# A change to a kernel

A Trainium2 kernel in raw Bass. Each change is traced through the code before it is run; then its result is given, and at the end why.

## The inputs

From the reference program:

~~~python
D_MODEL = 1024
BATCH = 1
SEQ = 256
DEPTH = 2
N_MIXERS = 4
N_PER_MIXER = tuple((DEPTH - m + N_MIXERS - 1) // N_MIXERS for m in range(N_MIXERS))
PLE_DIM = 256
ROPE_THETA = 10000.0
EPS = 1e-6
Q_BLOCK = 128
D_FF = (-((-8 * D_MODEL) // 3) + 255) // 256 * 256
GLA_HEADS = 4
GLA_DK = D_MODEL // 2
GLA_DV = D_MODEL
GLA_HK = GLA_DK // GLA_HEADS
GLA_HV = GLA_DV // GLA_HEADS
GLA_RANK = 16
GLA_TAU = 16.0
GLA_CHUNK = 64
GLA_IN = 2 * GLA_DK + 2 * GLA_DV + 2 * GLA_RANK
DIFF_HEAD_DIM = 64
DIFF_HEADS = D_MODEL // (2 * DIFF_HEAD_DIM)
DIFF_IN = 3 * D_MODEL
SSD_D_INNER = 2 * D_MODEL
SSD_HEAD_DIM = 64
SSD_HEADS = SSD_D_INNER // SSD_HEAD_DIM
SSD_GROUPS = 8
SSD_STATE = 128
SSD_CONV = 5
SSD_CHUNK = 128
SSD_CONV_DIM = SSD_D_INNER + 2 * SSD_GROUPS * SSD_STATE
SSD_IN = SSD_D_INNER + SSD_CONV_DIM + 2 * SSD_HEADS
DIL_PAIRS = ((128, 1), (512, 4), (2048, 16))
DIL_GROUPS = len(DIL_PAIRS)
DIL_HEADS = 16
DIL_HEAD_DIM = 64
DIL_WIDTH = DIL_HEADS * DIL_HEAD_DIM
def setup_inputs(seed=0):
    out = dict(first_inputs(seed))
    for name, value in second_inputs(seed + 1).items():
        if name != "x":
            out[name + "_2"] = value
    return out
def setup_inputs(seed=0):
    import zlib
    import numpy as np
    out = dict(_drawn_inputs(seed))
    spreads = {}
    factors = {'ple_norm': 4.369,
     'gla_b_gate_f': 8.0,
     'gla_b_gate_b': 8.0,
     'diff_lam_q1': 4.683,
     'diff_lam_k1': 6.922,
     'diff_lam_q2': 3.745,
     'diff_lam_k2': 6.36,
     'norm_g_2': 4.069,
     'q_norm_g_2': 8.0,
     'k_norm_g_2': 8.0}
    for name, (base, spread) in spreads.items():
        noise = np.random.default_rng([zlib.crc32(name.encode()), seed]).standard_normal(out[name].shape)
        drawn = base * np.exp(spread * noise) if base else spread * noise
        out[name] = jnp.asarray(drawn.astype(out[name].dtype))
    for name, factor in factors.items():
        out[name] = (out[name] * factor).astype(out[name].dtype)
    return out
~~~

## The kernel

This version passes the check below. Parts that the changes do not touch are left out, as marked.

~~~python
import math
from contextlib import ExitStack
import numpy as np
import concourse.bass as bass
from concourse import mybir
from concourse.alu_op_type import AluOpType as ALU
F32 = mybir.dt.float32
F32R = mybir.dt.float32r
U32 = mybir.dt.uint32
ACT = mybir.ActivationFunctionType
AXX = mybir.AxisListType.X
P = 128
SEQ, D = 256, 1024
TT = SEQ // P
KT = D // P
NW = 512
# ... lines 17 to 21 left out
HALF = D // 2
B = 32
MB_DIRECT = 8
GLA_H, GLA_HK, GLA_HV, GLA_C, GLA_R = 4, 128, 256, 64, 16
GLA_K = GLA_H * GLA_HK
DF_H, DF_HD = 8, 64
LAMBDA_INIT = 0.8 - 0.6 * math.exp(-0.3)
MB_H, MB_HD = 16, 64
CONV_K = 3
IN, OUT = KT // 2, [KT // 4] * 4
LAYER = [IN] * FT + [FKT // 2] * 2 + [IN, 1] * 2
TILES = [1] + [IN] * 6 + OUT + LAYER
GLA_IN, GLA_OUT, FFN_IN0 = 0, 7, 11
FFN_OUT0 = FFN_IN0 + FT
PLE0 = FFN_OUT0 + 2
DF_IN = PLE0 + 4
TILES += [IN] * 6 + OUT + LAYER
DF_OUT = DF_IN + 6
FFN_IN1 = DF_OUT + 4
FFN_OUT1 = FFN_IN1 + FT
PLE1 = FFN_OUT1 + 2
CV_IN = PLE1 + 4
TILES += [IN] * 8 + [IN] * 2
CV_OUT = CV_IN + 8
MB_IN = CV_OUT + 2
TILES += [IN] * 8 + OUT
MB_OUT = MB_IN + 8
END = [0]
for _n in TILES:
    END.append(END[-1] + _n)
UNITS = END[-1]
Z_COLS = 2 * GLA_R * KT
RAW, RING = 4, 8
Z_AT = 4
# ... lines 56 to 61 stand in the diff
def plan(first, tiles, steps, ends_first=False):
    base = END[first]
    found = [(base + u, 1, n, step, arg) for u, row in steps.items() for n, (step, arg) in enumerate(row)]
    found += [(END[first + t + 1], 0 if ends_first else 2, 0, "tile", t) for t in range(tiles)]
    return [(u, step, arg) for u, _, _, step, arg in sorted(found, key=lambda x: x[:3])]
GLA_ORDER = {
    "pe": (
        (4, "zT", 0), (5, "z4", 0), (7, "gates", 0), (11, "cumulate", 0), (11, "cumulate", 1), (14, "scores", 0),
        (17, "scores", 1), (17, "cross", 0), (17, "cross", 1), (18, "out", 0), (18, "out", 1), (22, "out", 2),
        (22, "out", 3), (23, "half", 0), (27, "half", 1),),
    "act": (
        (6, "expabs", 0), (7, "ln", 0), (9, "cumulate", 0), (10, "cumulate", 1), (13, "tile", 3), (17, "cross", 0),
        (17, "cross", 1), (18, "out", 0), (18, "tile", 4), (19, "out", 1), (21, "tile", 5), (23, "out", 2),
        (24, "out", 3), (25, "half", 0), (26, "tile", 6), (27, "half", 1),),
    "dve": (
        (4, "zT", 0), (4, "tile", 1), (5, "z4", 0), (5, "gates", 0), (7, "ln", 0), (9, "tile", 2),
        (10, "cumulate", 0), (11, "cumulate", 1), (13, "far", 0), (15, "scores", 0), (16, "far", 1),
        (16, "scores", 1), (19, "y", 0), (22, "y", 1), (24, "half", 0), (26, "y", 2), (26, "y", 3),
        (27, "half", 1),),
}
DF_ORDER = {
    "pe": (
        (1, "second", 0), (8, "qkT", 0), (11, "qkT", 1), (12, "qkT", 2), (13, "scores", 0), (13, "qkT", 3),
        (13, "scores", 1), (16, "scores", 2), (16, "aT", 0), (17, "qkT", 4), (18, "aT", 1), (18, "scores", 3),
        (19, "qkT", 5), (20, "qkT", 6), (20, "qkT", 7), (20, "scores", 4), (20, "aT", 2), (21, "scores", 5),
        (21, "av", 0), (21, "aT", 3), (21, "av", 1), (21, "scores", 6), (22, "scores", 7), (22, "aT", 4),
        (24, "pair", 0), (24, "av", 2), (24, "av", 3), (25, "aT", 5), (25, "av", 4), (25, "aT", 6), (25, "av", 5),
        (25, "aT", 7), (26, "pair", 1), (26, "av", 6), (26, "av", 7), (27, "pair", 2), (28, "pair", 3),),
    "act": (
        (4, "tile", 0), (8, "tile", 1), (9, "qkT", 0), (12, "qkT", 1), (12, "tile", 2), (12, "qkT", 2),
        (13, "qkT", 3), (14, "scores", 0), (15, "scores", 1), (16, "tile", 3), (16, "aT", 0), (16, "scores", 2),
        (17, "qkT", 4), (17, "aT", 1), (18, "scores", 3), (18, "qkT", 5), (19, "qkT", 6), (19, "qkT", 7),
        (20, "tile", 4), (20, "scores", 4), (20, "aT", 2), (20, "scores", 5), (20, "aT", 3), (21, "av", 1),
        (21, "scores", 6), (21, "aT", 4), (24, "scores", 7), (24, "pair", 0), (24, "tile", 5), (24, "av", 3),
        (24, "aT", 5), (25, "aT", 6), (26, "av", 5), (26, "aT", 7), (26, "pair", 1), (27, "av", 7), (28, "pair", 2),
        (28, "pair", 3),),
    "dve": (
# ... lines 99 to 103 left out
        (22, "soft", 6), (23, "pair", 0), (23, "osums", 1), (23, "soft", 7), (24, "norm", 1), (25, "osums", 2),
        (25, "pair", 1), (26, "norm", 2), (27, "osums", 3), (27, "norm", 3), (27, "pair", 2), (28, "pair", 3),),
# ... lines 106 to 148 left out
T_BANKS = (4, 5, 6, 7)
# ... lines 150 to 155 left out
class Count:
    def __init__(self, sem):
        self.sem, self.value, self.turn, self.rate = sem, {}, None, {}
# ... lines 159 to 161 left out
    def wait(self, eng, name, value):
        if self.turn is not None:
            eng.wait_ge(self.sem(name), self.turn * self.rate[name] + value)
        elif value > 0:
            eng.wait_ge(self.sem(name), value)
    def enter(self, turn, rate):
        self.turn, self.rate, self.before = turn, rate, dict(self.value)
    def leave(self, turns):
# ... lines 170 to 173 left out
        self.turn = None
def build(nc, stream, x, p, cols_d, rows_d, consts_d, wgate_d, out):
    ctx = ExitStack()
    with ctx:
# ... lines 178 to 180 left out
        def sem(name):
            if name not in sems:
                sems[name] = ctx.enter_context(nc.semaphore(name))
            return sems[name]
        bank = [ctx.enter_context(nc.psum_tensor(f"bank{b}", [P, NW], F32)) for b in range(8)]
        raw = sb("raw", [P, RAW, 2 * NW])
        whi = sb("whi", [P, RING, 2 * NW], F32R)
        wlo = sb("wlo", [P, RING, 2 * NW], F32R)
# ... lines 189 to 318 left out
        def _(sp):
# ... lines 320 to 332 left out
            SOURCE = list(range(UNITS))
            for tile in (GLA_OUT, DF_OUT, MB_OUT):
                n = END[tile]
                SOURCE[n + 1], SOURCE[n + 2] = n + 2, n + 1
            for tile in PAIRED:
                for n, (t, k) in enumerate(PAIR_ORDER):
                    SOURCE[END[tile] + n] = END[tile] + (KT // 2) * t + k
            SOURCE[END[CV_OUT] + 3], SOURCE[END[CV_OUT] + 4] = END[CV_OUT] + 4, END[CV_OUT] + 3
            def fetch(lo, hi):
                for n in range(lo, hi):
                    sp.wait_ge(sem("w_lo"), n - RAW + 1)
                    sp.dma_start(raw[:, n % RAW, :], stream[SOURCE[n]]).then_inc(sem(f"raw{n % RAW}"), 16)
            def upto(lo, hi):
                first, last = -(-lo // RAW), hi // RAW
                if last <= first:
                    fetch(lo, hi)
                    return
                fetch(lo, first * RAW)
                with sp.Fori(first, last) as i:
                    for u in range(RAW):
                        sp.wait_ge(sem("w_lo"), i * RAW + (u - RAW + 1))
                        sp.dma_start(raw[:, u, :], stream[i * RAW + u]).then_inc(sem(f"raw{u}"), 16)
                fetch(last * RAW, hi)
            def middle(n, tin):
                for t in range(FT):
# ... lines 358 to 367 left out
                    c.wait(sp, f"ffn_out{par}", c.value[f"ffn_out{par}"])
# ... lines 369 to 419 left out
            for n, (out_tile, tin) in enumerate(((GLA_OUT, FFN_IN0), (DF_OUT, FFN_IN1))):
                upto(done, END[out_tile])
                done = END[out_tile]
                done = second_blocks(2 * n, tin)
                fetch(done, done_at(tin) + 10)
                middle(n, tin)
                done = END[tin + FT] + 14
                done = half_blocks(n, tin + FT)
                done = gate_blocks(n, tin + FT + 2)
            done = second_blocks(4, CV_IN)
            fetch(done, done_at(CV_IN) + 10)
            for t in range(7):
                par, at = t % 2, done_at(CV_IN + t) + 10
                sp.wait_ge(sem("cv_blk"), t + 1)
                sp.dma_start(cv_dram[t], cblk[:, par, :]).then_inc(sem(f"cv_out{par}"), 16)
                fetch(at, at + 1)
                sp.wait_ge(sem(f"cv_out{par}"), 16 * (t // 2 + 1))
                if t >= 2:
                    sp.wait_ge(sem("cv_lhs"), t - 1)
                sp.dma_start(cland[:, par, :, :], cv_dram[t].rearrange("q n -> (q n)")
                             .rearrange("(i p w) -> p i w", i=P // B, p=P)).then_inc(sem(f"cv_land{par}"), 16)
                fetch(at + 1, done_at(CV_IN + t + 1) + 10)
            done = END[CV_IN + 8] + 10
            upto(done, END[MB_IN])
            done = max(done, END[MB_IN])
            done = second_blocks(5, MB_IN)
            for u, step, hd in mb_order("sp"):
                fetch(done, min(u + 10, UNITS))
                done = max(done, min(u + 10, UNITS))
                if step == "out":
                    sp.wait_ge(sem("mb_blk"), hd + 1)
                    sp.dma_start(mb_dram[hd], mblk[:, hd % 2, :]).then_inc(sem(f"mb_out{hd % 2}"), 16)
                elif step == "in":
                    sp.wait_ge(sem(f"mb_out{hd % 2}"), 16 * (hd // 2 + 1))
                    if hd >= 4:
                        sp.wait_ge(sem("mb_av"), hd // 2 - 1)
                    sp.dma_start(mpT[:, hd % 4, :].rearrange("p (i w) -> p i w", i=P // B),
# ... lines 457 to 468 stand in the diff
            def step(ins):
                ins.then_inc(sem("pool_step"), 1)
                c.wait(pool, "pool_step", c.up("pool_step"))
            def power(src, mean, dst, n, scale, eps=EPS):
                step(nc.gpsimd.tensor_scalar(mean, src, scale, eps, ALU.mult, ALU.add))
                return nc.gpsimd.tensor_tensor(dst, mean, neg_half[:, 0:n], ALU.pow)
            def row_norm(j):
                pool.wait_ge(sem("stats"), 4 * (j + 1))
                step(nc.gpsimd.tensor_tensor(ms[:, j, 0, :], stats[:, j, 0, :], stats[:, j, 1, :], ALU.add))
                power(ms[:, j, 0, :], ms[:, j, 1, :], rstd[:, j, :], TT, 1.0 / D).then_inc(sem("rstd"), 1)
            nc.gpsimd.memset(neg_half[:, :], -0.5).then_inc(sem("pool_step"), 1)
            c.wait(pool, "pool_step", c.up("pool_step"))
            row_norm(0)
            for hd in range(GLA_H):
                pool.wait_ge(sem("gla_sq"), TT * (hd + 1))
                both = slice(hd, TT * GLA_H, GLA_H)
                power(oss[:, 0, both], oss[:, 1, both], oss[:, 2, both], TT, 1.0 / GLA_HV)\
                    .then_inc(sem("gla_rstd"), 1)
            for j in (1, 2, 3):
                row_norm(j)
            def head_power(m, k, ss, dst, sig_ss, signal):
                pool.wait_ge(sem(sig_ss), TT * m + k + 1)
                nc.gpsimd.tensor_tensor(dst, ss[:, 0, k * 8:(k + 1) * 8], neg_half[:, 0:8], ALU.pow)\
                    .then_inc(sem(signal), 1)
            def df_onorm(n):
                pool.wait_ge(sem("df_oss"), n + 1)
                nc.gpsimd.tensor_tensor(dss[:, 2, 4 * n:4 * n + 4], dss[:, 1, 4 * n:4 * n + 4], neg_half[:, 0:4], ALU.pow)\
                    .then_inc(sem("df_orstd"), 1)
            for _, what, arg in df_order("pool"):
                if what == "sums":
                    for k in range(TT):
                        at = slice(k * 8, (k + 1) * 8)
                        dst = dqr[:, arg // 3, at] if arg in (0, 3) else dss[:, 2, at]
                        head_power(arg, k, dss, dst, "df_ss", "df_rstd")
# ... lines 503 to 510 left out
        def _(act):
# ... lines 512 to 514 left out
            def split_to(end):
                for u in range(pos[0], min(end, UNITS)):
                    c.wait(act, f"raw{u % RAW}", 16 * (u // RAW + 1))
                    if u >= RING:
                        c.wait(act, "w_used", u - RING + 1)
                    if u == 0:
                        A(wz[:, :, 0, :], raw[:, 0, 0:Z_COLS].rearrange("p (k n) -> p k n", k=KT), ACT.Copy)\
                            .then_inc(sem("w_hi"), 1)
                        continue
                    A(whi[:, u % RING, :], raw[:, u % RAW, :], ACT.Copy).then_inc(sem("w_hi"), 1)
                pos[0] = max(pos[0], min(end, UNITS))
            def lhs_hi(dst, gain, banks, kt0=None):
                kt0 = 2 * (banks[0] - T_BANKS[0]) if kt0 is None else kt0
                for n, b in enumerate(banks):
                    c.wait(act, "lhs_filled", c.up("lhs_filled"))
                    kt = kt0 + 2 * n
# ... lines 531 to 552 left out
            def squares(j, half):
                if j:
                    act.wait_ge(sem("h_new"), 4 * (j - 1) + 2 * (half + 1))
                for t in range(TT):
                    square(j, half, t)
            def square(j, half, t):
                c.wait(act, "stats", c.value.get("stats", 0))
                A(junk[:, :], h[:, t, half * HALF:(half + 1) * HALF], ACT.Square,
# ... lines 561 to 570 left out
            def evacuate(tile, j, dst, width, signal, func=ACT.Copy, scale=None):
                act.wait_ge(sem("rstd"), j + 1)
                c.wait(act, "w_used", done_at(tile))
# ... lines 574 to 587 left out
            A(whi[:, 1, 0:NW], raw[:, 1, 0:NW], ACT.Copy).then_inc(sem("w_hi_first"), 1)
            act.wait_ge(sem("raw1"), 16)
            A(whi[:, 1, NW:], raw[:, 1, NW:], ACT.Copy).then_inc(sem("w_hi"), 1)
# ... lines 591 to 606 left out
            for u, step, arg in gla_order("act"):
# ... lines 608 to 618 left out
                elif step == "cumulate":
                    for g in (2 * arg, 2 * arg + 1):
# ... lines 621 to 624 left out
                        for e, sign in enumerate((1.0, -1.0)):
# ... lines 626 to 630 left out
                elif step == "out":
                    act.wait_ge(sem("gla_head"), arg + 1)
                    for t in range(TT):
                        c.wait(act, "gla_sq", c.value.get("gla_sq", 0))
# ... lines 635 to 639 left out
            def ffn(n, src):
# ... lines 641 to 643 left out
                def tile(t):
                    split_to(done_at(t) + AHEAD)
                    c.wait(act, "w_used", done_at(t))
# ... lines 647 to 654 left out
                with act.Fori(0, turns) as i:
                    c.enter(i, {"w_used": 8, "w_hi": 8, "ffn_silu": 4, **{f"raw{r}": 32 for r in range(RAW)}})
# ... lines 657 to 680 left out
                for half in range(2):
                    t = tple + 2 * half
                    split_to(END[t + 1] + AHEAD - 2 * half)
                    c.wait(act, "w_used", END[t + 1])
# ... lines 685 to 706 left out
            def df_tile(t):
# ... lines 708 to 711 left out
                c.wait(act, "w_used", done_at(DF_IN + t))
# ... lines 713 to 756 left out
            for u, step, arg in df_order("act"):
# ... lines 758 to 768 left out
                elif step == "pair":
                    lhs_hi(X, lambda kt: cols[:, C_DF:C_DF + 1], (DF_Y_BANK[arg],), 2 * arg)
            ffn(1, Y)
            def conv_tile(t):
                split_to(done_at(t) + (3 if t == CV_IN else AHEAD))
                c.wait(act, "w_used", done_at(t))
# ... lines 775 to 783 left out
            with act.Fori(0, 2) as i:
                c.enter(i, {"w_used": 8, "w_hi": 8, "cv_act": 4, **{f"raw{r}": 32 for r in range(RAW)}})
# ... lines 786 to 791 left out
            def mb_tile(t):
                m = MB_QK.index(t) if t in MB_QK else None
                if m is not None:
                    act.wait_ge(sem("rstd"), 8)
                    c.wait(act, "w_used", done_at(MB_IN + t))
# ... lines 797 to 811 left out
            def mb_exp(hd):
# ... lines 813 to 817 left out
                for q in range(TT):
                    lo, hi = (0, P) if q == 0 else (P, 3 * P)
                    A(mp[:, hd % 4, lo:hi], ms2[:, hd % 2, lo:hi], ACT.Exp, bias=mstat[:, hd % 2, 2 + q:3 + q],
# ... lines 821 to 855 left out
            split_to(UNITS)
        @block.vector
        def _(dve):
# ... lines 859 to 861 left out
            def split_to(end):
                for u in range(pos[0], min(end, UNITS)):
                    c.wait(dve, "w_hi", u + 1)
                    if u == 0:
                        V.tensor_tensor(wz[:, :, 1, :], raw[:, 0, 0:Z_COLS].rearrange("p (k n) -> p k n", k=KT),
                                        wz[:, :, 0, :].bitcast(F32), ALU.subtract).then_inc(sem("w_lo"), 1)
                        continue
                    V.tensor_tensor(wlo[:, u % RING, :], raw[:, u % RAW, :],
                                    whi[:, u % RING, :].bitcast(F32), ALU.subtract).then_inc(sem("w_lo"), 1)
                pos[0] = max(pos[0], min(end, UNITS))
            def lhs_lo(dst, gain, banks, kt0=None):
                kt0 = 2 * (banks[0] - T_BANKS[0]) if kt0 is None else kt0
                for n, b in enumerate(banks):
                    c.wait(dve, "lhs_hi", c.up("lhs_hi"))
                    kt = kt0 + 2 * n
                    if gain is None:
                        V.tensor_tensor(dst[1][:, kt:kt + 2, :], bank[b][:, :].rearrange("p (k s) -> p k s", k=2),
                                        dst[0][:, kt:kt + 2, :].bitcast(F32), ALU.subtract)\
                            .then_inc(sem("lhs"), 1)
                        continue
# ... lines 882 to 885 left out
                    last.then_inc(sem("lhs"), 1)
            def norm_gain(j):
                return lambda kt: cols[:, C_NORM + j * KT + kt:C_NORM + j * KT + kt + 1]
            def residual(tile, half, end=None):
                end = END[tile + 1] if end is None else end
                split_to(end + AHEAD - 2)
                c.wait(dve, "w_used", end)
                for t in range(TT):
                    V.tensor_tensor(h[:, t, half * HALF:(half + 1) * HALF], h[:, t, half * HALF:(half + 1) * HALF],
                                    bank[2 * (tile % 2) + t][:, :], ALU.add).then_inc(sem("h_new"), 1)
            def second_blk(news):
                for q in range(2):
                    for t in range(TT):
                        if q == 0:
                            dve.wait_ge(sem("h_new"), news + t + 1)
                        at = slice(HALF + q * 2 * P, HALF + (q + 1) * 2 * P)
# ... lines 902 to 904 left out
            def second_lo(j, dst, r, base):
                split_to(base + 8)
                for q in range(2):
                    for k in range(2):
                        kt = 4 + 2 * q + k
                        dve.wait_ge(sem("g_hi"), 4 * r + 2 * q + k + 1)
                        for t in range(TT):
                            at = slice(t * P, (t + 1) * P)
                            part = sland[:, q, :, :].rearrange("p i (k t b) -> p k t i b", k=2, t=TT)[:, k, t]
                            last = V.scalar_tensor_tensor(dst[1][:, kt, at].rearrange("p (i b) -> p i b", b=B), part,
# ... lines 915 to 932 left out
            for part in (0, 32):
                for d in range(2):
                    V.tensor_copy(spread[part:part + 32, d * 64:(d + 1) * 64].rearrange("p (t n) -> p t n", t=TT)[:, :, 0:GLA_R],
                                  ident[part:part + 32, part + d * GLA_R:part + (d + 1) * GLA_R].unsqueeze(1)
# ... lines 937 to 998 left out
            for u, step, arg in gla_order("dve"):
# ... lines 1000 to 1012 left out
                elif step == "tile":
                    dve.wait_ge(sem("gla_zT"), 1)
                    dve.wait_ge(sem("w_used"), done_at(GLA_IN + arg))
# ... lines 1016 to 1051 left out
            def ffn(n, src):
                tin, tout, tple = layer(n)
                j = 3 * n + 1
                def product(t):
                    split_to(done_at(t) + AHEAD)
                    for k in range(TT):
                        c.wait(dve, "ffn_silu", c.up("ffn_silu"))
# ... lines 1059 to 1065 left out
                def blocks(t):
                    par = (t - tin) % 2
                    c.wait(dve, f"ffn_out{par}", c.value.get(f"ffn_out{par}", 0))
                    c.wait(dve, "ffn_mid", c.value["ffn_mid"])
# ... lines 1070 to 1079 left out
                def parts(t, kt, at):
# ... lines 1081 to 1085 left out
                    c.wait(dve, f"ffn_land{par}", c.up(f"ffn_land{par}", 16))
                    V.tensor_scalar(rows_of(0), src_ap, 1.0, None, ALU.mult).then_inc(sem("ffn_hi"), 1)
                    c.wait(dve, "ffn_hi", c.up("ffn_hi"))
# ... lines 1089 to 1097 left out
                with dve.Fori(0, turns) as i:
                    c.enter(i, {"w_hi": 8, "w_lo": 8, "ffn_silu": 4, "ffn_mid": 4, "ffn_hi": 2, "ffn_lhs": 2,
# ... lines 1100 to 1117 left out
                for t in range(TT):
                    dve.wait_ge(sem("h_new"), 12 * n + 4 + t + 1)
                    V.transpose(hblk[:, :].rearrange("p (f k t b) -> p t f k b", f=P // B, t=TT, b=B)[:, t],
                                h[:, t, 0:HALF].rearrange("p (k b f) -> p f k b", b=B, f=P // B)).then_inc(sem("h_blk"), 1)
# ... lines 1122 to 1135 left out
                for half in range(2):
# ... lines 1137 to 1139 left out
                    c.wait(dve, "w_used", END[t + 2])
# ... lines 1141 to 1143 left out
                    for k in range(TT):
                        dve.wait_ge(sem("ple_gated"), TT * (2 * n + half) + k + 1)
                        V.tensor_tensor(h[:, k, half * HALF:(half + 1) * HALF], h[:, k, half * HALF:(half + 1) * HALF],
                                        gated[:, k, :], ALU.add).then_inc(sem("h_new"), 1)
                        if half == 0:
                            dve.wait_ge(sem("h_new"), 12 * n + 8 + k + 1)
                            V.transpose(gblk[:, k, :].rearrange("p (f k b) -> p f k b", f=P // B, b=B),
                                        h[:, k, 0:HALF].rearrange("p (k b f) -> p f k b", b=B, f=P // B))\
# ... lines 1152 to 1176 left out
            for w in range(2):
                for m in range(2):
                    g = rows[:, (R_GQ, R_GK)[w] + m * DF_HD:(R_GQ, R_GK)[w] + (m + 1) * DF_HD]
                    lo, hi = m * DF_HD, (m + 1) * DF_HD
                    by = (1.0, DF_HD ** 0.5)[w]
                    V.scalar_tensor_tensor(rot[:, w, 0, :, lo:hi], cos, by, g.unsqueeze(1).to_broadcast([P, TT, DF_HD]),
                                           ALU.mult, ALU.mult)
                    V.scalar_tensor_tensor(rot[:, w, 1, :, lo:lo + HD2], sin[:, :, 0:HD2], by,
                                           g[:, HD2:DF_HD].unsqueeze(1).to_broadcast([P, TT, HD2]), ALU.mult, ALU.mult)
                    V.scalar_tensor_tensor(rot[:, w, 1, :, lo + HD2:hi], sin[:, :, HD2:DF_HD], by,
# ... lines 1187 to 1193 left out
            V.tensor_reduce(lam[:, 0:2], do[:, 0, 0:2 * DF_HD].rearrange("p (a e) -> p a e", a=2), AXX, ALU.add)\
                .then_inc(sem("df_lam"), 1)
            def head_sums(t, sq, ss, sig_sq, sig_ss, sig_rstd):
                for k in range(TT):
# ... lines 1198 to 1200 left out
                    V.tensor_reduce(ss[:, 0, k * 8:(k + 1) * 8], sq[:, k, :, :], AXX, ALU.add).then_inc(sem(sig_ss), 1)
# ... lines 1202 to 1207 left out
            def df_rope(t, k):
                w = (0, 1, 1, 0)[t]
                for k in (k,):
# ... lines 1211 to 1226 left out
                    V.tensor_tensor(xt, xt, dm2[:, k, :], ALU.add).then_inc(sem("df_rope"), 1)
# ... lines 1228 to 1245 left out
            def df_soft(hd):
# ... lines 1247 to 1253 left out
                for q in range(TT):
                    V.scalar_tensor_tensor(DF_P[hd][:, 0, q, :], DF_P[hd][:, 1, q, :], stt[:, q:q + 1],
                                           DF_P[hd][:, 0, q, :], ALU.mult, ALU.add).then_inc(sem("df_a"), 1)
            def df_osums(n):
                dve.wait_ge(sem("df_osq"), n + 1)
                V.tensor_reduce(dss[:, 1, 4 * n:4 * n + 4].rearrange("p (q a) -> p q a", q=TT),
                                osq[:, :, 2 * (n % 2):2 * (n % 2) + 2, :], AXX, ALU.add).then_inc(sem("df_oss"), 1)
# ... lines 1261 to 1270 left out
            for u, step, arg in df_order("dve"):
# ... lines 1272 to 1287 left out
                elif step == "pair":
# ... lines 1289 to 1292 left out
            def conv_product(t):
                split_to(done_at(t) + (3 if t == CV_IN else AHEAD))
                for k in range(TT):
                    c.wait(dve, "cv_act", c.up("cv_act"))
# ... lines 1297 to 1302 left out
            def conv_blocks(t):
                par = (t - CV_IN) % 2
                c.wait(dve, f"cv_out{par}", c.value.get(f"cv_out{par}", 0))
                c.wait(dve, "cv_prod", c.value["cv_prod"])
# ... lines 1307 to 1309 left out
            def conv_parts(t, blk, at, last=False):
                par = (t - CV_IN) % 2
                split_to(at + AHEAD)
                if last:
                    dve.wait_ge(sem("cv_T_filled"), 1)
                    part = [bank[T_BANKS[par]][:, m * SEQ:(m + 1) * SEQ].rearrange("p (t i b) -> p t i b", t=TT, b=B)
                            for m in range(2)]
                else:
                    c.wait(dve, f"cv_land{par}", c.up(f"cv_land{par}", 16))
                    part = [cland[:, par, :, :].rearrange("p i (m t b) -> p m t i b", m=2, t=TT)[:, m] for m in range(2)]
                def tap(k):
                    return cols[:, bass.ds(blk * CONV_K + (C_CONV + k), 1)]
                def step(ins):
                    ins.then_inc(sem("cv_step"), 1)
                    c.wait(dve, "cv_step", c.up("cv_step"))
                step(V.tensor_copy(cu[:, par, CONV_K - 1:].rearrange("p (t i b) -> p t i b", t=TT, b=B), part[0]))
                step(V.tensor_scalar(cc[:, 0, :], cu[:, par, 0:SEQ], tap(0), None, ALU.mult))
                step(V.scalar_tensor_tensor(cc[:, 1, :], cu[:, par, 1:SEQ + 1], tap(1), cc[:, 0, :],
                                            ALU.mult, ALU.add))
                step(V.scalar_tensor_tensor(cc[:, 2, :], cu[:, par, 2:SEQ + 2], tap(2), cc[:, 1, :],
                                            ALU.mult, ALU.add))
                step(V.tensor_tensor(*(cc[:, n, :].rearrange("p (t i b) -> p t i b", t=TT, b=B) for n in (3, 2)), part[1],
# ... lines 1332 to 1342 left out
            with dve.Fori(0, 2) as i:
                c.enter(i, {"w_hi": 8, "w_lo": 8, "cv_act": 4, "cv_prod": 4, "cv_step": 12, "cv_lhs": 2,
# ... lines 1345 to 1364 left out
            def mb_max(hd):
# ... lines 1366 to 1369 left out
                V.scalar_tensor_tensor(ms2[:, hd % 2, 0:3 * P], consts[:, K_DIST:K_DIST + 3 * P], slope,
                                       bank[4 + hd % 2][:, 0:3 * P], ALU.mult, ALU.add)\
# ... lines 1372 to 1391 left out
                V.tensor_tensor(z4, z4, mrec[:, :, 4 * g:4 * g + 4].unsqueeze(3).to_broadcast([P, TT, 4, MB_HD]),
                                ALU.mult).then_inc(sem("mb_zn"), 1)
            def mb_y(g):
                dve.wait_ge(sem("mb_zT_filled"), g + 1)
                if g < MB_GROUPS - 1:
                    dve.wait_ge(sem("mb_oT"), g + 1)
                else:
                    dve.wait_ge(sem("mb_av"), MB_PAIRS)
                    dve.wait_ge(sem("mb_zT"), 1)
                for k in range(2):
                    at = slice(k * SEQ, (k + 1) * SEQ)
                    oT, zT_ = (moT[:, 2 * g + k, :], bank[4 + g % 2][:, at]) if g < MB_GROUPS - 1 \
                        else (bank[7][:, at], mzT[:, at])
                    V.tensor_tensor(moT[:, 2 * g + k, :], oT, zT_, ALU.mult).then_inc(sem("mb_y"), 1)
            def mb_ylo(g):
                for k in (2 * g, 2 * g + 1):
                    dve.wait_ge(sem("mb_yhi"), k + 1)
                    V.tensor_tensor(Y[1][:, k, :], moT[:, k, :], Y[0][:, k, :].bitcast(F32), ALU.subtract)\
                        .then_inc(sem("mb_lhs"), 1)
            for u, step, arg in mb_order("dve"):
                split_to(u + AHEAD)
                if step == "sums":
                    head_sums(arg, msq65, mss, "mb_sq", "mb_ss", "mb_rstd")
                elif step == "unit":
                    dve.wait_ge(sem("mb_in"), TT * (MB_QK[arg] + 1))
                    head_unit(arg, arg, mtok, mss, "mb_rstd", "mb_unit", 1 + arg % 2)
                elif step == "max":
                    mb_max(arg)
                elif step == "blk":
                    mb_blocks(arg)
                elif step == "zn":
                    mb_zn(arg)
                elif step == "y":
                    mb_y(arg)
                elif step == "ylo":
# ... lines 1427 to 1436 stand in the diff
            T = nc.tensor
            free = {}
            def claim(b):
                if b in free:
                    c.wait(pe, *free[b])
            UPPER = {"lhs": ("lhs_hi", 1), "mb_lhs": ("mb_yhi", 1), "cv_lhs": ("cv_step", 6), "ffn_lhs": ("ffn_hi", 1)}
            def product(tile, lhs, signal, kt0=0, need=None, hooks=(), beside=None, part=None,
                        only=None, at=None, turned=False, inside=None):
                pair = 2 * (tile % 2)
                hooks = dict(hooks)
                n = TILES[tile]
                for k in range(n) if only is None else (only,):
                    u = END[tile] + k if at is None else at
                    if beside is not None:
                        beside(u)
                    if k in hooks:
                        hooks[k]()
                    if k == 0 and part != 1:
                        claim(pair)
                        claim(pair + 1)
                    fresh = None if need is None else need[kt0 // 2 + k]
                    upper = None if fresh is None else fresh[2] if len(fresh) == 3 else \
                        (UPPER[fresh[0]][0], UPPER[fresh[0]][1] * fresh[1]) if fresh[0] in UPPER else None
                    if u == 1:
                        pe.wait_ge(sem("x_first"), 1)
                        pe.wait_ge(sem("w_hi_first"), 1)
                    elif upper is not None:
                        c.wait(pe, *upper)
                    elif fresh is not None:
                        c.wait(pe, *fresh)
                    if u != 1:
                        c.wait(pe, "w_hi", u + 1)
                    terms = ((0, whi), (0, wlo), (1, whi))
# ... lines 1470 to 1481 stand in the diff
                        kt = kt0 + 2 * k + kk
                        last = T.matmul(bank[pair + t][:, :],
# ... lines 1484 to 1497 stand in the diff
                        inside(u)
                    if i == 2 and upper is not None:
                        c.wait(pe, *fresh[:2])
                    if i == 1:
                        c.wait(pe, "w_lo", u + 1)
                    for kk in range(2):
                        if u == 1 and i == 0 and kk == 1:
                            c.wait(pe, *upper)
                            c.wait(pe, "w_hi", 2)
                        for hd in range(GLA_H):
                            last = T.matmul(bank[pair + hd // 2][:, hd % 2 * SEQ:(hd % 2 + 1) * SEQ],
                                            w[:, u % RING, kk * NW + hd * P:kk * NW + (hd + 1) * P], lhs[a][:, kt + kk, :],
                                            start=k == kk == i == hd % 2 == 0, stop=k == n - 1 and kk == 1 and i == 1,
                                            skip_group_check=True)
                last.then_inc(sem("w_used"), 1)
            def lhs_T(src, banks, kt0=None):
                need = []
                kt0 = 2 * (banks[0] - T_BANKS[0]) if kt0 is None else kt0
                for n, b in enumerate(banks):
                    claim(b)
                    for k in range(2):
                        for t in range(TT):
                            kt = kt0 + 2 * n + k
                            last = T.transpose(bank[b][:, k * SEQ + t * P:k * SEQ + (t + 1) * P],
                                               src[:, t, kt * P:(kt + 1) * P], ident)
                    last.then_inc(sem("lhs_filled"), 1)
                    free[b] = ("lhs", c.up("lhs"))
                    need.append(free[b])
                return need
            def second_need(r):
                return [("g_lhs", 2 * r + q + 1, ("g_hi", 4 * r + 2 * q + 2)) for q in range(2)]
            def first_tiles(tile, lhs, signal, need, beside=None):
                for n, (t, k) in enumerate(PAIR_ORDER):
                    product(tile + t, lhs, signal if k == 3 else None, need=need if t == 0 else None,
                            beside=beside, only=k, at=END[tile] + n)
            def h_T(half, version):
                pe.wait_ge(sem("h_new"), 4 * (version - 1) + 2 * (half + 1))
                return lhs_T(h, (4, 5) if half == 0 else (6, 7))
            def parts(tile, lhs, need, beside, version=None):
                got = []
                for n, (t, k) in enumerate(((0, 0), (1, 0), (0, 1), (1, 1))):
                    product(tile + t, lhs, None, part=0, need=need if t == 0 else None, beside=beside,
                            only=k, at=END[tile] + n)
                for t in range(2):
                    hooks = [(1, lambda: got.extend(h_T(0, version)))] if version and t == 1 else ()
                    product(tile + 2 + t, lhs, "h_new", kt0=4, part=1, need=need if t == 0 else None, beside=beside,
                            hooks=hooks)
                return got
            def chained(tile, lhs, signal, version, need=None, hooks=()):
                got = []
                product(tile, lhs, signal, need=need, hooks=hooks)
                product(tile + 1, lhs, signal, hooks=[(2, lambda: got.extend(h_T(0, version)))])
                return got
            pe.wait_ge(sem("warm"), 1)
            for n in range(WARM):
                last = T.matmul(bank[1][:, 0:SEQ], warm[:, 0:P], warm[:, :], start=True, stop=True)
            last.then_inc(sem("w_used"), 1)
# ... lines 1555 to 1559 left out
            for n in range(KEEP):
                T.matmul(bank[1][:, 0:SEQ], warm[:, 0:P], warm[:, :], start=True, stop=True)
            need += [("lhs", n + 1) for n in range(1, KT // 2)]
            def z_product():
                claim(6)
                pe.wait_ge(sem("w_lo"), 1)
                pe.wait_ge(sem("lhs"), KT // 2)
                for kt in range(KT):
                    for a in range(2):
                        last = T.matmul(bank[6][0:4 * GLA_R, 0:SEQ], wz[:, kt, :, :].rearrange("p i n -> p (i n)"),
# ... lines 1570 to 1572 left out
            def z_factors():
                pe.wait_ge(sem("gla_diag"), 3)
                claim(4)
                for t in range(TT):
                    last = T.matmul(bank[4][:, t * P:(t + 1) * P], gtmp[:, 2, 0:P],
# ... lines 1578 to 1580 left out
            def z_spread():
# ... lines 1582 to 1584 left out
                claim(5)
                T.matmul(bank[5][:, 0:SEQ], spread[:, :], zT[:, :], start=True, stop=True)\
                    .then_inc(sem("gla_z4_filled"), 1)
                free[5] = ("gla_z4", 1)
            def pre_gates():
                pe.wait_ge(sem("gla_z4"), 1)
                pe.wait_ge(sem("wg_in"), 8 * 16)
                for g in range(4):
                    claim(T_BANKS[g])
                for g in range(4):
                    r = slice(32 * g, 32 * g + GLA_R + 1)
                    T.matmul(bank[T_BANKS[g]][:, :], zR[r, (g % 2) * P:(g % 2 + 1) * P], wg[r, :], start=True, stop=True)\
                        .then_inc(sem("gla_pre"), 1)
                    free[T_BANKS[g]] = ("gla_abs", g + 1)
            def cumulate(d):
                pe.wait_ge(sem("gla_la"), 4)
                pe.wait_ge(sem("consts_in"), 16)
                for g in (2 * d, 2 * d + 1):
                    claim(T_BANKS[g])
                    for k in range(2):
                        for t in range(TT):
                            hd = 2 * (g % 2) + k
                            last = T.matmul(bank[T_BANKS[g]][:, k * SEQ + t * P:k * SEQ + (t + 1) * P],
# ... lines 1608 to 1611 left out
            def gla_cross(d):
# ... lines 1613 to 1615 left out
                claim(b)
                for hd in range(GLA_H):
                    last = T.matmul(bank[b][:, hd * P:(hd + 1) * P], kD[:, d, hd * SEQ + GLA_C:hd * SEQ + 3 * GLA_C],
# ... lines 1619 to 1621 left out
            def gla_scores(t):
                pe.wait_ge(sem("gla_gated"), 6)
                for d in range(2):
                    claim(S_BANK[t][d])
                    for hd in range(GLA_H):
                        for half in range(2):
                            at = slice(hd * SEQ + t * P + half * GLA_C, hd * SEQ + t * P + (half + 1) * GLA_C)
                            to = hd * P + half * GLA_C
                            T.matmul(bank[S_BANK[t][d]][half * GLA_C:(half + 1) * GLA_C, to:to + GLA_C],
                                     kE[:, d, at], qE[:, d, at], start=True, stop=True, skip_group_check=True)
                pe.wait_ge(sem("gla_kD"), 6)
                for hd in range(GLA_H):
                    for d in range(2):
                        key, query = d * GLA_C, (1 - d) * GLA_C
                        k0 = hd * SEQ + GLA_EDGE[t] * GLA_C
                        q0 = hd * SEQ + t * P + query
                        last = T.matmul(bank[S_BANK[t][d]][key:key + GLA_C, hd * P + query:hd * P + query + GLA_C],
                                        kD[:, d, k0:k0 + GLA_C], qE[:, d, q0:q0 + GLA_C],
                                        start=True, stop=True, skip_group_check=True)
# ... lines 1641 to 1643 left out
            def gla_o(hd):
# ... lines 1645 to 1648 left out
                claim(b)
                for t in range(TT):
                    at = slice(t * GLA_HV, (t + 1) * GLA_HV)
                    T.matmul(bank[b][:, at], probs[:, t, hd * P:(hd + 1) * P],
# ... lines 1653 to 1655 left out
                    last = T.matmul(bank[b][:, at], cross[:, 1 - t, hd * P:(hd + 1) * P],
# ... lines 1657 to 1660 left out
            def gla_beside(u):
                if u == Z_AT:
                    z_product()
                for at, step, arg in gla_order("pe"):
                    if at != u:
                        continue
# ... lines 1667 to 1689 left out
            def ffn(n, src, got):
# ... lines 1691 to 1695 left out
                with pe.Fori(0, turns) as i:
                    c.enter(i, {"w_hi": 8, "w_lo": 8, "w_used": 8, "ffn_mid": 4})
# ... lines 1698 to 1706 left out
                product(tout, M, "h_new", need=need)
                product(tout + 1, M, "h_new")
# ... lines 1709 to 1718 left out
                c.up("h_new", 4)
                return half1
            half = ffn(0, X, got)
            def df_T(n):
# ... lines 1723 to 1727 left out
                claim(at)
                for k in range(2):
                    for tt in range(TT):
                        last = T.transpose(bank[at][:, k * SEQ + tt * P:k * SEQ + (tt + 1) * P],
# ... lines 1732 to 1734 left out
            def df_scores(hd):
                if hd % 2 == 0:
                    pe.wait_ge(sem("df_T"), (3, 4, 7, 8)[hd // 2])
                for b in DF_S_BANKS[hd]:
                    claim(b)
                for q in range(TT):
                    for m in range(2):
                        r = slice(m * DF_HD, (m + 1) * DF_HD)
                        last = T.matmul(bank[DF_S_BANKS[hd][m]][:, q * SEQ:(q + 1) * SEQ], dT[r, 0, hd, q * P:(q + 1) * P],
# ... lines 1744 to 1747 left out
            def df_aT(hd):
                pe.wait_ge(sem("df_a"), TT * (hd + 1))
                claim(6)
                for k in range(TT):
                    for q in range(TT):
                        last = T.transpose(bank[6][:, k * SEQ + q * P:k * SEQ + (q + 1) * P],
# ... lines 1754 to 1756 left out
            def df_av(hd):
# ... lines 1758 to 1761 left out
                if hd % 2 == 0:
                    claim(b)
                    free[b] = ("df_o", hd // 2 + 1)
                for q in range(TT):
                    for k in range(TT):
                        last = T.matmul(bank[b][:, q * SEQ + (hd % 2) * P:q * SEQ + (hd % 2 + 1) * P],
# ... lines 1768 to 1771 left out
            def df_beside(u):
                for at, step, arg in df_order("pe"):
                    if at != u:
                        continue
# ... lines 1776 to 1785 left out
                    elif step == "pair":
# ... lines 1787 to 1792 left out
            def cv_T(t):
                b = T_BANKS[(t - CV_IN) % 2]
                c.wait(pe, "cv_prod", TT * (t - CV_IN + 1))
                claim(b)
                for m in range(2):
                    for tt in range(TT):
                        last = T.transpose(bank[b][:, m * SEQ + tt * P:m * SEQ + (tt + 1) * P],
# ... lines 1800 to 1804 left out
            with pe.Fori(0, 2) as i:
                c.enter(i, {"w_hi": 8, "w_lo": 8, "w_used": 8, "cv_prod": 4})
# ... lines 1807 to 1818 left out
            product(CV_OUT, Y, "h_new", need=cv_need, only=3, at=out_at + 4)
            product(CV_OUT + 1, Y, None, only=1, at=out_at + 5)
            product(CV_OUT + 1, Y, None, only=2, at=out_at + 6, hooks=[(2, lambda: got.extend(h_T(0, 7)))])
            product(CV_OUT + 1, Y, "h_new", only=3, at=out_at + 7)
            def mb_T(m):
                pe.wait_ge(sem("mb_unit"), TT * (m + 1))
                for b in range(2):
                    claim(4 + b)
                    for k in range(2):
                        for tt in range(TT):
                            last = T.transpose(bank[4 + b][:, k * SEQ + tt * P:k * SEQ + (tt + 1) * P],
# ... lines 1830 to 1832 left out
            def mb_scores(i):
                if i % 4 == 0:
                    pe.wait_ge(sem("mb_T"), 4 * (i // 4 + 1))
                for m in range(2):
                    claim(4 + m)
                for q in range(TT):
                    for m in range(2):
                        r = slice(m * MB_HD, (m + 1) * MB_HD)
                        last = T.matmul(bank[4 + m][:, (0, P)[q]:(P, 3 * P)[q]], mT[r, 0, i, q * P:(q + 1) * P],
# ... lines 1842 to 1845 left out
            def mb_pT(hd):
                pe.wait_ge(sem("mb_exp"), TT * (hd + 1))
                claim(6)
                for n in range(3):
                    last = T.transpose(bank[6][:, n * P:(n + 1) * P], mp[:, hd % 4, n * P:(n + 1) * P], ident)
                last.then_inc(sem("mb_pT_filled"), 1)
                free[6] = ("mb_pT", hd + 1 - MB_DIRECT)
            def mb_av(i):
# ... lines 1854 to 1859 left out
                if i % 2 == 0:
                    claim(7)
                    free[7] = ("mb_oT", i // 2 + 1)
                c0 = i % 2 * SEQ
                for k in range(TT):
                    for m in range(2):
                        hd = 2 * i + m
                        last = T.matmul(bank[7][m * MB_HD:(m + 1) * MB_HD, c0 + k * P:c0 + SEQ],
# ... lines 1868 to 1870 left out
                                        start=k == 0, stop=True, skip_group_check=True)
                last.then_inc(sem("mb_av"), 1)
            def mb_zT(g):
                b = 4 + g % 2
                pe.wait_ge(sem("mb_zn"), g + 1)
                claim(b)
                for k in range(2):
                    for t in range(TT):
                        kt = 2 * g + k
                        last = T.transpose(bank[b][:, k * SEQ + t * P:k * SEQ + (t + 1) * P],
# ... lines 1881 to 1884 left out
            def mb_beside(u):
                for at, step, arg in mb_order("pe"):
                    if at != u:
                        continue
# ... lines 1889 to 1901 left out
            parts(MB_OUT, Y, halves, mb_beside)
# ... lines 1903 to 1910 left out
def _parts(w):
    return np.concatenate([_units(w[k:k + HALF], _plain(D)) for k in (0, HALF)])
# ... lines 1913 to 1922 left out
    half = DF_HD // 2
# ... lines 1924 to 1932 left out
def kernel(**inputs):
# ... lines 1934 to 1951 left out
    cols = np.concatenate(
        [g.reshape(-1, P).T for g in norms + [a["gla_g_out"][0], a["diff_g_sub"][0]]]
# ... lines 1954 to 1970 left out
~~~

## The check

Each version is built for the chip and then run in the instruction-level simulator with its race detector on. The run must end, and the outputs must be finite and agree with the reference within bounds. A version can fail by a data race, a semaphore race, a deadlock, NaN or inf, wrong values, a read of memory that it has not written, or a refusal by the build. The simulator fills memory that was never written with NaN and refuses most reads of bytes that still belong to an earlier tile.

## Change 1, to the kernel above

~~~diff
--- before.py
+++ after.py
@@ -56,6 +56,7 @@
 WARM, KEEP = 4, 2
 AHEAD = 6
 PAIRED = (FFN_IN0, FFN_IN1, CV_IN, MB_IN)
+LAST = ((0, 0, NW), (1, 0, NW // 2), (1, NW // 2, NW))
 PAIR_ORDER = ((0, 0), (0, 1), (1, 0), (1, 1), (0, 2), (0, 3), (1, 2), (1, 3))
 def done_at(tile):
     return END[tile + 1] + (2 if tile in PAIRED else 0)
@@ -457,12 +458,14 @@
                                  mb_dram[hd].rearrange("q n -> (q n)").rearrange("(i p w) -> p i w", i=P // B, p=P))\
                         .then_inc(sem(f"mb_land{hd // 2 % 2}"), 16)
             fetch(done, UNITS)
-            for half in range(2):
-                for t in range(TT):
-                    sp.wait_ge(sem("h_new"), 28 + 2 * half + t + 1)
-                    sp.dma_start(out[t * P:(t + 1) * P, half * HALF:(half + 1) * HALF],
-                                 h[:, t, half * HALF:(half + 1) * HALF]).then_inc(sem("out_done"), 16)
-            sp.wait_ge(sem("out_done"), 64)
+            for t in range(TT):
+                sp.wait_ge(sem("h_new"), 28 + t + 1)
+                sp.dma_start(out[t * P:(t + 1) * P, 0:HALF], h[:, t, 0:HALF]).then_inc(sem("out_done"), 16)
+            for n, (t, lo, hi) in enumerate(LAST):
+                sp.wait_ge(sem("h_new"), 30 + n + 1)
+                sp.dma_start(out[t * P:(t + 1) * P, HALF + lo:HALF + hi], h[:, t, HALF + lo:HALF + hi])\
+                    .then_inc(sem("out_done"), 16)
+            sp.wait_ge(sem("out_done"), 16 * (TT + len(LAST)))
         @block.gpsimd
         def _(pool):
             c = Count(sem)
@@ -1427,10 +1430,10 @@
                     mb_ylo(arg)
             split_to(UNITS)
             residual(MB_OUT + 2, 0)
-            for t in range(TT):
-                dve.wait_ge(sem("last"), t + 1)
-                V.tensor_tensor(h[:, t, HALF:], h[:, t, HALF:], bank[2 * ((MB_OUT + 3) % 2) + t][:, :], ALU.add)\
-                    .then_inc(sem("h_new"), 1)
+            for n, (t, lo, hi) in enumerate(LAST):
+                dve.wait_ge(sem("last"), n + 1)
+                V.tensor_tensor(h[:, t, HALF + lo:HALF + hi], h[:, t, HALF + lo:HALF + hi],
+                                bank[2 * ((MB_OUT + 3) % 2) + t][:, lo:hi], ALU.add).then_inc(sem("h_new"), 1)
         @block.tensor
         def _(pe):
             c = Count(sem)
@@ -1470,12 +1473,14 @@
                     if turned:
                         turned_unit(u, pair, k, kt0 + 2 * k, lhs, upper, fresh, n, inside)
                         continue
+                    if u == UNITS - 1:
+                        last_unit(u, pair, k, kt0 + 2 * k, lhs, n)
+                        continue
                     order = [(t, kk, i) for t in range(TT) for kk in range(2) for i in range(3)]
-                    if u != UNITS - 1:
-                        order.sort(key=lambda x: x[2])
+                    order.sort(key=lambda x: x[2])
                     for turn, (t, kk, i) in enumerate(order):
                         a, w = terms[i]
-                        if turn == (1 if u == UNITS - 1 else 4):
+                        if turn == 4:
                             c.wait(pe, "w_lo", u + 1)
                         if turn == 8 and upper is not None:
                             c.wait(pe, *fresh[:2])
@@ -1484,14 +1489,20 @@
                                         lhs[a][:, kt, t * P:(t + 1) * P],
                                         w[:, u % RING, kk * NW:(kk + 1) * NW],
                                         start=part != 1 and k == kk == i == 0,
-                                        stop=part != 0 and k == n - 1 and kk == 1 and i == 2)
-                        if u == UNITS - 1 and kk == 1 and i == 2:
-                            last.then_inc(sem("last"), 1)
-                    if u != UNITS - 1:
-                        last.then_inc(sem("w_used"), 1)
+                                        stop=part != 0 and kk == 1 and i == 2 and (k == n - 1 or u == UNITS - 2))
+                    last.then_inc(sem("w_used"), 1)
                 if signal is not None:
                     for t in range(TT):
                         free[pair + t] = (signal, c.up(signal))
+            def last_unit(u, pair, k, kt, lhs, n):
+                c.wait(pe, "w_lo", u + 1)
+                for t, lo, hi in LAST:
+                    for kk in range(2):
+                        for a, w in ((0, whi), (0, wlo), (1, whi)):
+                            last = T.matmul(bank[pair + t][:, lo:hi], lhs[a][:, kt + kk, t * P:(t + 1) * P],
+                                            w[:, u % RING, kk * NW + lo:kk * NW + hi],
+                                            start=False, stop=True, skip_group_check=True)
+                    last.then_inc(sem("last"), 1)
             def turned_unit(u, pair, k, kt, lhs, upper, fresh, n, inside):
                 for i, a, w in ((0, 0, whi), (2, 1, whi), (1, 0, wlo)):
                     if i == 2 and inside is not None:
~~~

### Trace

1. The hunks in order.
- Hunk 1 adds `LAST = ((0, 0, NW), (1, 0, NW // 2), (1, NW // 2, NW))`, that is (0,0,512), (1,0,256), (1,256,512).
- Hunk 2 (SP): four output DMAs become 2 + 3. It touches `h_new`, `out_done`, `h` and `out`.
- Hunk 3 (DVE): the last residual runs over `LAST`. It touches `last`, `h_new`, `h[:, t, HALF+lo:HALF+hi]` and `bank[2 * ((MB_OUT + 3) % 2) + t][:, lo:hi]`.
- Hunk 4 (PE): unit `UNITS - 1` goes to `last_unit`. The special order and the wait at turn 1 leave the general path.
- Hunk 5 (PE): `stop` is also set at `u == UNITS - 2`, and `w_used` is incremented without a condition. The new `last_unit` writes `bank[pair + t][:, lo:hi]` with `start=False`.

2. Which tile is the last unit? `OUT = [KT // 4] * 4` gives four tiles of 2 units, and `TILES` ends with `OUT` at `MB_OUT`. `parts` calls `product(tile + 2 + t, ..., kt0=4, part=1)`, so tile `MB_OUT + 3` has n = 2. Its k = 0 is `UNITS - 2` and its k = 1 is `UNITS - 1`. `last_unit` receives kt = 4 + 2 = 6 and reads `lhs[a][:, 6]` and `[:, 7]`, both inside KT = 8. `pair = 2 * (tile % 2)` equals the DVE expression `2 * ((MB_OUT + 3) % 2)`. Call the two banks P0 (t = 0) and P1 (t = 1).

3. Waits that go with the removed path. `c.wait(pe, "w_hi", u + 1)` stands above the branch and still runs. The old wait on `w_lo` at turn 1 is replaced by `c.wait(pe, "w_lo", u + 1)` at the head of `last_unit`, which is earlier. The wait `c.wait(pe, *fresh[:2])` at turn 8 is skipped. For t = 1, `need=need if t == 0 else None` makes `fresh` and `upper` None, so that wait never fired here. The `Y` parts were awaited by tile `MB_OUT + 2` earlier in the PE stream. `w_used` was not incremented for the last unit before, and `continue` skips it now, so its count is unchanged.

4. Values of the accumulation. Each slice receives kk in 0..1 times three terms, six matmuls, the same six terms as before. The weight columns `kk * NW + lo:kk * NW + hi` are 0:256 and 512:768 for (1,0,256), and 256:512 and 768:1024 for (1,256,512). They match the output columns lo:hi. Does `stop=True` at `UNITS - 2` lose the partial sum? The Trainium skill, page "PSUM — Partial Sum Buffer", states that `last_mm` has no observable effect and that the bits stay set until the next `first_mm` on that bank and quadrant. The `start=True` for P0 and P1 came in part 0, at tile `MB_OUT + 1`. No printed line starts those banks again, so `start=False` adds onto the full-width sum. The arithmetic holds.

5. Semaphore counts. `last` now reaches 1, 2, 3, and DVE waits n + 1 = 1, 2, 3. Only PE increments it, and each increment is attached to a matmul. `h_new` stands at 28 before `residual(MB_OUT + 2, 0)`, reaches 29 and 30 there, then 31, 32, 33 in the new loop, all from DVE. SP waits 29, 30 for the first half and `30 + n + 1` = 31, 32, 33 for the slices, so each store follows the add that writes its bytes. `out_done` ends at 16 × 5 = 80, and the only wait is for the full 80. The slices cover row block 0, columns 512:1024, and row block 1, columns 512:768 and 768:1024. The output is fully written and no wait lacks its increment.

6. The last unit on PE and DVE, run by hand.
- n = 0: PE issues six matmuls into P0[:, 0:512] and `last` becomes 1. DVE reads P0 while PE writes P1. These are different banks, as in the passing version.
- n = 1: PE issues six matmuls into P1[:, 0:256] and `last` becomes 2. DVE passes `dve.wait_ge(sem("last"), 2)` and reads P1[:, 0:256] on all 128 partitions.
- n = 2: PE issues six matmuls into P1[:, 256:512] straight after, on all 128 partitions, and `last` becomes 3.

Does anything order the DVE read at n = 1 against the PE writes at n = 2? The loop `for t, lo, hi in LAST` in `last_unit` holds no wait and no `claim`. DVE waits for `last` ≥ 2 only, and the n = 2 matmuls are not complete before `last` = 3. PE does not wait on `h_new` = 32 either. The two accesses are unordered in both directions.

7. Do disjoint columns make this safe? A bank is `[P, NW]` fp32, 512 × 4 = 2048 bytes per partition, one PSUM bank. Bytes 0..1023 are read and bytes 1024..2047 are written, in the same bank and in all four quadrants. The Trainium skill, page "PSUM — Partial Sum Buffer", states that two engines on one bank and quadrant collide whether they touch the same bytes or disjoint columns, and that PSUM is to be guarded by bank and quadrant, not by address. This is a bank conflict between a TensorE write and a VectorE read of P1. The missing order is in the program text, so it exists on every schedule, although the actual overlap in time depends on how long the n = 0 add holds DVE. The passing version released each bank only after its last matmul (`kk == 1 and i == 2` per t), which kept the engines on separate banks.

8. Remaining places. The DVE add has one PSUM input and one SBUF input and writes fp32 to SBUF, which is legal. Its neighbours n = 1 and n = 2 touch disjoint columns of `h[:, 1]`, 512:768 and 768:1024, so there is no same-engine read after write. The store of 512:768 reads `h` after `h_new` = 32 while DVE writes 768:1024, which are different bytes. The matmul outputs are 256 fp32 columns starting at byte 0 or 1024 of a bank, inside one bank. `skip_group_check=True` stands on every matmul that follows the early `stop`, as in `mb_av`. The dtype declaration of `Y` is in lines left out. No SBUF or PSUM space is added.

9. Weighing. Counts, indices and values close in steps 3 to 5, and no printed line points to a refusal at build. One fault remains: the DVE read of `bank[P1][:, 0:256]`, released by `last` = 2, is unordered with the six matmuls of `last_unit` into `bank[P1][:, 256:512]`. It would be met at the end of the run, before any output is compared. The forecast is a data race in the form of a PSUM bank conflict.

Verdict before the run: it fails with a data race (chance of passing: 17 in 100).

### Result

The version failed with a data race.

~~~text
PsumBankConflict: PSUM bank conflict (core 0): DVE READ(bank1) and the earlier PE WRITE(bank1) both use PSUM bank 1, partitions 0-31, and nothing orders them: the earlier instruction is PE instruction #4135 and engine DVE is only synchronized with PE instructions through #4129.
Prior Instruction I-9358 :  PE Matmult out=[dt.float32@bank1_set+256:[[512, 128], [1, 256]]] in=[dt.float32r@whi_set+768:[[8192, 128], [1, 256]], dt.float32r@y_lo_set+1920:[[2048, 128], [1, 128]]] start_tensor_calc=False stop_tensor_calc=True tile_size=(128, 128) tile_position=(0, 0)  update:S[last]++1
Current Instruction I-4600 : DVE TensorTensor wait:S[last]>=2 out=[dt.float32@h_set+1536:[[2048, 128], [1, 256]]] in=[dt.float32@h_set+1536:[[2048, 128], [1, 256]], dt.float32@bank1_set:[[512, 128], [1, 256]]] op=AluOpType.add  update:S[h_new]++1
~~~

## Trying a fix

Steps 6 and 7 found it: I-4600, released by `last` >= 2 (PE #4129), reads bank1 columns 0:256 while I-9358 (PE #4135) writes 256:512. Both row-block-1 adds must wait for `last` = 3; mending the DVE wait keeps slices and separate stores.

~~~diff
--- before.py
+++ after.py
@@ -1432,5 +1432,5 @@
             residual(MB_OUT + 2, 0)
             for n, (t, lo, hi) in enumerate(LAST):
-                dve.wait_ge(sem("last"), n + 1)
+                dve.wait_ge(sem("last"), 1 if t == 0 else len(LAST))
                 V.tensor_tensor(h[:, t, HALF + lo:HALF + hi], h[:, t, HALF + lo:HALF + hi],
                                 bank[2 * ((MB_OUT + 3) % 2) + t][:, lo:hi], ALU.add).then_inc(sem("h_new"), 1)
~~~

The first add still reads bank 0 after `last` = 1, while PE writes bank 1. Both later adds start after `last` = 3, when PE has made its final write to bank 1. PE reaches 3 without waiting on DVE, so no deadlock arises, and `h_new` still ends at 33. The overlap of the second add with the last six matmuls is given up. A hidden fault in the resumed accumulation or the narrower stores remains a small risk. Chance of passing: 93 in 100.

The patched version passed the check.

The passing run confirms the ordering and the outputs; nothing was run on a chip. The patch cures the fault: no PE write to bank 1 remains when it is read. It gives up the first row-block-1 add's overlap with the last six matmuls. "Must" is too strong: a wait of PE on `h_new` >= 32 before the last six matmuls would also order the two accesses. "PE reaches 3 without waiting on DVE" is false: `c.wait(pe, "w_lo", u + 1)` waits on DVE, whose `split_to(UNITS)` comes earlier.

## Why change 1 failed

The rule comes from the Trainium skill, "PSUM — Partial Sum Buffer": two engines must be ordered per bank and quadrant, even on disjoint columns. Before the change, `last` rose only after a bank's final matmul, which protected each read.

A chip would be harmed whenever the accesses overlap: that page reports `PSUM_COLLISION` and mostly wrong read data (not run).

The trace in hindsight. Steps 6 and 7 decided it, and they hold.

Step 3 rested on left-out lines for the waits on the `Y` parts, since `halves` is not printed. Step 5 took `h_new` = 28 from the constant in the SP code instead of counting it. Step 8 supported `skip_group_check=True` by pointing to `mb_av`; the failing run already showed that the build accepted it. Step 8 also says that the matmul outputs are 256 columns wide; the first slice of `LAST` is 512 wide, a whole bank, which is also legal.

The failing run stopped at the conflict, before the outputs were compared. The patched version keeps the early `stop`, the `start=False` matmuls and the five stores, and its pass bears out the values of step 4 and the counts of step 5 together. The trace named no second fault, and the run of the patched version showed none.

To carry over. When a change splits a matmul output into column slices so that evacuation starts earlier, check which PSUM bank each slice occupies. Accesses of two different engines to the same bank and quadrant must be ordered, whichever columns they touch; here that means the DVE read against every TensorE write to its bank, not only the writes to its own columns.
